# GEGLU kernel re-tiled into sixteen-row blocks: three shared SBUF buffers hold input and output, with a new load, compute and store schedule and new semaphores

A Trainium2 kernel in Tile, reviewed for correctness before it was run.

## The reference

~~~python
import numpy as np
from scipy.special import erf
def setup_inputs():
    batch, seq, dim = (32, 512, 2048)
    return {'x': np.random.randn(batch, seq, dim).astype(np.float32)}
def reference(x: np.ndarray) -> np.ndarray:
    half_dim = x.shape[-1] // 2
    x1, x2 = (x[..., :half_dim].copy(), x[..., half_dim:].copy())
    gelu_x1 = 0.5 * x1 * (1 + erf(x1 / np.sqrt(2)))
    return (gelu_x1 * x2).astype(np.float32)
import numpy as _np_drawn
_drawn = setup_inputs
def setup_inputs():
    _np_drawn.random.seed(182683824)
    return _drawn()
~~~

## The kernel before

This version passed the check below.

~~~python
from contextlib import ExitStack
import concourse.bass as bass
import concourse.tile as tile
from concourse import bass_utils, mybir
from concourse._compat import with_exitstack
GELU = mybir.ActivationFunctionType.Gelu
@with_exitstack
def kernel_body(
    ctx: ExitStack,
    tc: tile.TileContext,
    x: bass.AP,
    out: bass.AP,
):
    nc = tc.nc
    P = nc.NUM_PARTITIONS
    x_flat = x.flatten_outer_dims()
    out_flat = out.flatten_outer_dims()
    n_rows, dim = x_flat.shape
    half = dim // 2
    R = 8
    x_t = x_flat.rearrange("(n p r) d -> n p r d", p=P, r=R)
    o_t = out_flat.rearrange("(n p r) d -> n p r d", p=P, r=R)
    n_tiles = x_t.shape[0]
    x_bufs = [nc.alloc_sbuf_tensor(f"x{k}_tile", [P, R, dim], x.dtype) for k in range(2)]
    o_bufs = [nc.alloc_sbuf_tensor(f"o{k}_tile", [P, R, half], out.dtype) for k in range(2)]
    first = [nc.alloc_semaphore(f"first{j}") for j in range(2)]
    ready = [nc.alloc_semaphore(f"ready{k}") for k in range(2)]
    gelu_done = nc.alloc_semaphore("gelu_done")
    mul_done = nc.alloc_semaphore("mul_done")
    tail_stored = nc.alloc_semaphore("tail_stored")
    n = {sem.name: 0 for sem in [*first, *ready, gelu_done, mul_done, tail_stored]}
    def counted(ins, sem, by):
        ins.then_inc(sem, by)
        n[sem.name] += by
    def load(i, rows, sem, queue=nc.sync):
        ins = queue.dma_start(out=x_bufs[i % 2][:, rows, :], in_=x_t[i][:, rows, :])
        counted(ins, sem, 16)
        return ins
    def store(queue, i, rows, sem):
        queue.wait_ge(mul_done, n[mul_done.name])
        counted(
            queue.dma_start(out=o_t[i][:, rows, :], in_=o_bufs[i % 2][:, rows, :]), sem, 16
        )
    for ins in (
        load(0, slice(0, 4), first[0]),
        load(0, slice(4, 8), first[1], nc.scalar),
        load(1, slice(0, 8), ready[1]),
    ):
        tc.no_tile_sem_insts.add(ins.ins.name)
    tc.close()
    tc.compile()
    for i in range(n_tiles):
        k = i % 2
        last = i == n_tiles - 1
        pieces = i == 0 or last
        steps = ((0, 2), (2, 4), (4, 8)) if pieces else ((0, 5), (5, 8))
        for lo, hi in steps:
            rows = slice(lo, hi)
            if i == 0 and lo % 4 == 0:
                nc.scalar.wait_ge(first[lo // 4], 16)
            elif lo == 0:
                nc.scalar.wait_ge(ready[k], n[ready[k].name])
            counted(
                nc.scalar.activation(
                    out=o_bufs[k][:, rows, :], in_=x_bufs[k][:, rows, :half], func=GELU
                ),
                gelu_done,
                1,
            )
            nc.vector.wait_ge(gelu_done, n[gelu_done.name])
            counted(
                nc.vector.tensor_mul(
                    out=o_bufs[k][:, rows, :],
                    in0=o_bufs[k][:, rows, :],
                    in1=x_bufs[k][:, rows, half:],
                ),
                mul_done,
                1,
            )
            if pieces and hi % 4 == 0:
                if last:
                    store(nc.sync, i, slice(hi - 4, hi), tail_stored)
                else:
                    store(nc.scalar, i, slice(hi - 4, hi), ready[k])
        if not pieces:
            if i == n_tiles - 2:
                store(nc.sync, i, slice(0, R), tail_stored)
            else:
                store(nc.scalar, i, slice(0, R), ready[k])
        if i + 2 < n_tiles:
            nc.sync.wait_ge(mul_done, n[mul_done.name])
            load(i + 2, slice(0, R), ready[k])
    nc.scalar.drain()
    for sem in (*first, *ready):
        nc.scalar.sem_clear(sem)
    nc.vector.drain()
    nc.vector.sem_clear(gelu_done)
    nc.sync.sem_clear(mul_done)
    nc.sync.wait_ge(tail_stored, n[tail_stored.name]).then_inc(
        tail_stored, -n[tail_stored.name]
    )
_INS = ['x']
_OUTS = [((32, 512, 1024), 'float32')]
def kernel(**inputs):
    import numpy as _np
    import concourse.bacc as _bacc
    import concourse.tile as _tile
    from concourse import mybir as _mybir
    from concourse.bass_utils import run_bass_kernel_spmd as _run
    nc = _bacc.Bacc("TRN2", target_bir_lowering=False, num_devices=1)
    arrays, args = {}, []
    for name in _INS:
        a = _np.ascontiguousarray(inputs[name])
        if a.dtype.kind in "iu":
            a = a.astype(_np.int64)
        arrays[f"in_{name}_dram"] = a
        args.append(nc.dram_tensor(f"in_{name}_dram", a.shape, _mybir.dt.from_np(a.dtype), kind="ExternalInput").ap())
    for i, (shape, dtype) in enumerate(_OUTS):
        dt = _mybir.dt.from_np(_np.dtype(dtype))
        args.append(nc.dram_tensor(f"out_{i}_dram", shape, dt, kind="ExternalOutput").ap())
    with _tile.TileContext(nc) as tc:
        kernel_body(tc, *args)
    r = _run(nc, [arrays], core_ids=[0])
    got = tuple(r.results[0][f"out_{i}_dram"] for i in range(len(_OUTS)))
    return got[0]
~~~

## The change

The kernel computes gelu(x1) * x2 with two alternating buffers for the first eight rows of each sixteen-row block and one buffer for the other eight. The separate output buffers go away: the even half is activated in place and its products are packed into slots 0 to 7. The odd half's results then go into the freed slots 8 to 15. Each block except the last leaves in one store of 64 KiB per partition, and the next loads start as soon as a buffer is free.

~~~diff
--- before.py
+++ after.py
@@ -17,82 +17,86 @@
     out_flat = out.flatten_outer_dims()
     n_rows, dim = x_flat.shape
     half = dim // 2
     R = 8
-    x_t = x_flat.rearrange("(n p r) d -> n p r d", p=P, r=R)
-    o_t = out_flat.rearrange("(n p r) d -> n p r d", p=P, r=R)
-    n_tiles = x_t.shape[0]
-    x_bufs = [nc.alloc_sbuf_tensor(f"x{k}_tile", [P, R, dim], x.dtype) for k in range(2)]
-    o_bufs = [nc.alloc_sbuf_tensor(f"o{k}_tile", [P, R, half], out.dtype) for k in range(2)]
-    first = [nc.alloc_semaphore(f"first{j}") for j in range(2)]
-    ready = [nc.alloc_semaphore(f"ready{k}") for k in range(2)]
+    B = 2 * R
+    x_t = x_flat.rearrange("(n p r) d -> n p r d", p=P, r=B)
+    o_t = out_flat.rearrange("(n p r) d -> n p r d", p=P, r=B)
+    n_blocks = x_t.shape[0]
+    bufs = [nc.alloc_sbuf_tensor(f"x{k}_tile", [P, B, half], x.dtype) for k in range(3)]
+    odd = bufs[1]
+    even_ready = [nc.alloc_semaphore(f"even_ready{k}") for k in range(2)]
+    odd_ready = nc.alloc_semaphore("odd_ready")
     gelu_done = nc.alloc_semaphore("gelu_done")
     mul_done = nc.alloc_semaphore("mul_done")
     tail_stored = nc.alloc_semaphore("tail_stored")
-    n = {sem.name: 0 for sem in [*first, *ready, gelu_done, mul_done, tail_stored]}
+    n = {sem.name: 0 for sem in [*even_ready, odd_ready, gelu_done, mul_done, tail_stored]}
     def counted(ins, sem, by):
         ins.then_inc(sem, by)
         n[sem.name] += by
-    def load(i, rows, sem, queue=nc.sync):
-        ins = queue.dma_start(out=x_bufs[i % 2][:, rows, :], in_=x_t[i][:, rows, :])
+    def even(i):
+        return bufs[2 * (i % 2)]
+    def load(buf, i, first_row, sem):
+        ins = nc.sync.dma_start(
+            out=buf[:].rearrange("p (r two) h -> p r (two h)", two=2),
+            in_=x_t[i][:, first_row : first_row + R, :],
+        )
         counted(ins, sem, 16)
         return ins
-    def store(queue, i, rows, sem):
+    def load_even(i):
+        return load(even(i), i, 0, even_ready[i % 2])
+    def load_odd(i):
+        return load(odd, i, R, odd_ready)
+    def store(queue, i, lo, hi, sem):
         queue.wait_ge(mul_done, n[mul_done.name])
+        counted(queue.dma_start(out=o_t[i][:, lo:hi, :], in_=even(i)[:, lo:hi, :]), sem, 16)
+    def compute(x_buf, gelu_buf, gelu_slots, out_buf, out_slots, lo, hi):
         counted(
-            queue.dma_start(out=o_t[i][:, rows, :], in_=o_bufs[i % 2][:, rows, :]), sem, 16
+            nc.scalar.activation(
+                out=gelu_buf[:, gelu_slots, :], in_=x_buf[:, 2 * lo : 2 * hi : 2, :], func=GELU
+            ),
+            gelu_done,
+            1,
         )
-    for ins in (
-        load(0, slice(0, 4), first[0]),
-        load(0, slice(4, 8), first[1], nc.scalar),
-        load(1, slice(0, 8), ready[1]),
-    ):
+        nc.vector.wait_ge(gelu_done, n[gelu_done.name])
+        counted(
+            nc.vector.tensor_mul(
+                out=out_buf[:, out_slots, :],
+                in0=gelu_buf[:, gelu_slots, :],
+                in1=x_buf[:, 2 * lo + 1 : 2 * hi : 2, :],
+            ),
+            mul_done,
+            1,
+        )
+    for ins in (load_even(0), load_odd(0), load_even(1)):
         tc.no_tile_sem_insts.add(ins.ins.name)
     tc.close()
     tc.compile()
-    for i in range(n_tiles):
-        k = i % 2
-        last = i == n_tiles - 1
-        pieces = i == 0 or last
-        steps = ((0, 2), (2, 4), (4, 8)) if pieces else ((0, 5), (5, 8))
-        for lo, hi in steps:
-            rows = slice(lo, hi)
-            if i == 0 and lo % 4 == 0:
-                nc.scalar.wait_ge(first[lo // 4], 16)
-            elif lo == 0:
-                nc.scalar.wait_ge(ready[k], n[ready[k].name])
-            counted(
-                nc.scalar.activation(
-                    out=o_bufs[k][:, rows, :], in_=x_bufs[k][:, rows, :half], func=GELU
-                ),
-                gelu_done,
-                1,
-            )
-            nc.vector.wait_ge(gelu_done, n[gelu_done.name])
-            counted(
-                nc.vector.tensor_mul(
-                    out=o_bufs[k][:, rows, :],
-                    in0=o_bufs[k][:, rows, :],
-                    in1=x_bufs[k][:, rows, half:],
-                ),
-                mul_done,
-                1,
-            )
-            if pieces and hi % 4 == 0:
-                if last:
-                    store(nc.sync, i, slice(hi - 4, hi), tail_stored)
-                else:
-                    store(nc.scalar, i, slice(hi - 4, hi), ready[k])
-        if not pieces:
-            if i == n_tiles - 2:
-                store(nc.sync, i, slice(0, R), tail_stored)
-            else:
-                store(nc.scalar, i, slice(0, R), ready[k])
-        if i + 2 < n_tiles:
+    for i in range(n_blocks):
+        buf = even(i)
+        last = i == n_blocks - 1
+        ready = even_ready[i % 2]
+        nc.scalar.wait_ge(ready, n[ready.name])
+        for lo, hi in ((0, 4), (4, 8)):
+            compute(buf, buf, slice(2 * lo, 2 * hi, 2), buf, slice(lo, hi), lo, hi)
+        if last:
+            store(nc.sync, i, 0, R, tail_stored)
+        nc.scalar.wait_ge(mul_done, n[mul_done.name])
+        nc.scalar.wait_ge(odd_ready, n[odd_ready.name])
+        for lo, hi in ((0, 2), (2, 4), (4, 6), (6, 8)) if last else ((0, 4), (4, 8)):
+            out_slots = slice(R + lo, R + hi)
+            compute(odd, buf, out_slots, buf, out_slots, lo, hi)
+            if last and hi % 4 == 0:
+                store(nc.sync, i, R + hi - 4, R + hi, tail_stored)
+        if not last:
             nc.sync.wait_ge(mul_done, n[mul_done.name])
-            load(i + 2, slice(0, R), ready[k])
+            load_odd(i + 1)
+            store(nc.scalar, i, 0, B, ready)
+            if i + 2 < n_blocks:
+                nc.sync.wait_ge(ready, n[ready.name])
+                load_even(i + 2)
     nc.scalar.drain()
-    for sem in (*first, *ready):
+    for sem in (*even_ready, odd_ready):
         nc.scalar.sem_clear(sem)
     nc.vector.drain()
     nc.vector.sem_clear(gelu_done)
     nc.sync.sem_clear(mul_done)
~~~

## The check

The check is the build for the chip, then a run in the instruction-level simulator with its race detector on. The run must end, and the outputs must be finite and agree with the reference within bounds. The ways it can end:

A. it passes
B. a data race: two accesses to the same memory (SBUF, PSUM or DRAM) that nothing orders, a PSUM bank conflict among them
C. a semaphore race: a wait that different increments can meet, or an increment or clear that is not ordered with a wait and can change what the wait sees
D. deadlock or hang: instructions wait on each other for ever, whether the build finds the cycle, the simulator stops, or the run times out
E. NaN or inf turns up in an output or on the way
F. wrong values: finite, but they differ from the reference by more than the check allows
G. a read of memory that was never written or still holds another tile's data, or an access out of bounds
H. the build refuses the kernel: no space, an operand or instruction that the hardware rules do not allow, or a check of the builder such as low-precision accumulation
I. the chip stops the program with an error

## The review, before the run

**Space and shapes.** There are 16384 rows and B = 16, so `n_blocks` is 8. Three buffers of 16 × 1024 fp32 take 192 KiB per partition, the same as before. The load view `"p (r two) h -> p r (two h)"` puts x1 of row r in slot 2r and x2 in slot 2r+1. The slices `2 * lo : 2 * hi : 2` and `2 * lo + 1 : 2 * hi : 2` select matching rows. Even results land in slots 0–7 and odd results in 8–15, which matches `o_t[i]`. Safe.

**Overlap inside one multiply.** The first even multiply reads slots 0,2,4,6 and 1,3,5,7 and writes 0–3. Slot r is written from 2r and 2r+1, so ascending order never overwrites an unread input. An fp32 `tensor_tensor` has no two-port mode (the Trainium skill, "VectorE: DVE Perf Modes"), so the order is ascending.

**Between the two even multiplies.** The second writes slots 4–7, which the first reads. Only `nc.vector.wait_ge(gelu_done, ...)` stands between them, and that does not wait for the first multiply. This is a write after a read on one in-order engine, so it should hold. A detector that demands a semaphore even here would call it a data race.

**Scalar against Vector.** The second GELU touches only slots 8–14, which the first multiply does not use. Odd GELUs overwrite slots 8–15 only after `nc.scalar.wait_ge(mul_done, n[mul_done.name])`. Safe.

**Buffer reuse.** `load_odd(i + 1)` follows a Sync wait for every multiply of block i, and those multiplies cover the GELU reads through `gelu_done`. `load_even(i + 2)` follows `nc.sync.wait_ge(ready, n[ready.name])`, which includes block i's store. Safe.

**Counts.** `even_ready[0]` goes 16 (load 0), 32 (store 0, waited on by Sync), 48 (load 2, waited on by Scalar), and so on to 112 at load 6. `odd_ready` rises by 16 per block and is waited on each time. `mul_done` ends at 7·4 + 6 = 34, and Sync waits for 34 before clearing it. Vector waits for the last `gelu_done` before clearing that. No circular wait appears.

**The end of the kernel, the least trusted place.** At i = 6 the code is still under `if not last`, so it runs `store(nc.scalar, i, 0, B, ready)` with `ready = even_ready[0]`. That takes the expected count from 112 to 128.

The Sync wait is guarded by `if i + 2 < n_blocks`, and 8 < 8 is false. Block 7 waits on `even_ready[1]`, so nobody waits for 128.

Scalar then runs `nc.scalar.drain()` and `nc.scalar.sem_clear(sem)` on `even_ready[0]`. A drain waits for the engine to go idle. The DMA's increments arrive separately, as data lands (the Trainium skill, "DMA: Bandwidth & Descriptors"). The last sixteen increments are therefore unordered with the clear.

The final Sync wait covers only `tail_stored`, which block 6's store does not increment. The older code sent the store of `n_tiles - 2` to `tail_stored`, which closed exactly this gap.

Simulated timing may let the 8 MiB store finish during block 7, but no line orders the two. If the increments land late, the semaphore keeps a nonzero value after the clear, and the kernel's end does not wait for that output.

**Other clears.** `even_ready[1]` last rises with load 7, which Scalar waits for. The earlier Sync waits on both even semaphores precede loads that Scalar waits for. `odd_ready` is fully waited on.

**Numerics.** The same GELU and fp32 multiply as before; every slot is loaded before it is read.

Chances: A 0.17, B 0.18, C 0.56, D 0.02, E 0.01, F 0.02, G 0.01, H 0.02, I 0.01.

Forecast: C

## The result

The version failed with a data race.

~~~text
RaceCondition: Single-core race (core 0)
WRITE(x0_tile) without proper synchronization with prior op READ(x0_tile) which is DVE instruction #1, but this WRITE is only synchronized with DVE instructions through #0.
Prior Instruction I-89 : DVE TensorTensor wait:S[gelu_done]>=1 out=[dt.float32@x0_tile_set:[[16384, 128], [1, 4096]]] in=[dt.float32@x0_tile_set:[[16384, 128], [2048, 4], [1, 1024]], dt.float32@x0_tile_set+1024:[[16384, 128], [2048, 4], [1, 1024]]] op=AluOpType.mult  update:S[mul_done]++1
Current Instruction I-92 : DVE TensorTensor wait:S[gelu_done]>=2 out=[dt.float32@x0_tile_set+4096:[[16384, 128], [1, 4096]]] in=[dt.float32@x0_tile_set+8192:[[16384, 128], [2048, 4], [1, 1024]], dt.float32@x0_tile_set+9216:[[16384, 128], [2048, 4], [1, 1024]]] op=AluOpType.mult  update:S[mul_done]++1
~~~

## The repair

A later version passed the same check. Against the failing version:

~~~diff
--- before.py
+++ after.py
@@ -76,8 +76,7 @@
         last = i == n_blocks - 1
         ready = even_ready[i % 2]
         nc.scalar.wait_ge(ready, n[ready.name])
-        for lo, hi in ((0, 4), (4, 8)):
-            compute(buf, buf, slice(2 * lo, 2 * hi, 2), buf, slice(lo, hi), lo, hi)
+        compute(buf, buf, slice(0, B, 2), buf, slice(0, R), 0, R)
         if last:
             store(nc.sync, i, 0, R, tail_stored)
         nc.scalar.wait_ge(mul_done, n[mul_done.name])
@@ -90,7 +89,7 @@
         if not last:
             nc.sync.wait_ge(mul_done, n[mul_done.name])
             load_odd(i + 1)
-            store(nc.scalar, i, 0, B, ready)
+            store(nc.scalar, i, 0, B, ready if i + 2 < n_blocks else tail_stored)
             if i + 2 < n_blocks:
                 nc.sync.wait_ge(ready, n[ready.name])
                 load_even(i + 2)
~~~

## Which parts matter

Each of these was run through the same check:

- only the part of the repair at lines 79 to 80 (from `for lo, hi in ((0, 4), (4, 8)):`) of the failing version: failed with a semaphore race ("SemaphoreRace: Activation (I-235) clears semaphore 100:even_ready0 from 128 to 0 but is not ordered after these increments of it, which may then land after it: /   Activation (I-209) (incremented it to 128)")
- only the part of the repair at lines 93 to 93 (from `store(nc.scalar, i, 0, B, ready)`) of the failing version: failed with a data race, as before

## Why

**The fault.** The even half of a block is computed in place by two calls:

`for lo, hi in ((0, 4), (4, 8)):`
`compute(buf, buf, slice(2 * lo, 2 * hi, 2), buf, slice(lo, hi), lo, hi)`

The input row r sits in slots 2r and 2r+1, and its product goes to slot r. The first multiply reads slots 0 to 7 and writes slots 0 to 3. The second reads slots 8 to 15 and writes slots 4 to 7. So the second multiply writes slots that the first one reads.

The only wait in front of a multiply is `nc.vector.wait_ge(gelu_done, n[gelu_done.name])`. The second multiply therefore waits for the second GELU. That GELU follows the first on Scalar, and no wait on `mul_done` stands between them. Nothing the second multiply waits on implies that the first has finished. Only their place in the same Vector queue orders them.

**How the message arises.** The first `counted` activation raises the expected `gelu_done` to 1 and the next raises it to 2. Both belong to the loop above at i = 0, where `even(0)` is `bufs[0]`, named `x0_tile`. This fits `wait:S[gelu_done]>=1` on I-89 and `wait:S[gelu_done]>=2` on I-92.

One slot is 1024 elements. I-89 reads from offsets 0 and 1024 with step 2048 and count 4, which is slots 0 to 7. I-92 writes 4096 elements from `x0_tile_set+4096`, which is slots 4 to 7. The overlap is exactly those four slots. The message says the write is ordered with DVE instructions only through #0, while the read is #1.

**The repair at lines 79 to 80.** One `compute` over rows 0 to 8 replaces the loop. There is now one GELU and one multiply, so the pair of unordered instructions no longer exists. This is a cure for that pair.

Inside the single multiply, row r writes slot r. Slot r was read at row r // 2, which is never later than r, so ascending order is safe. The Trainium skill's "VectorE: DVE Perf Modes" page lists fp32 `tensor_tensor` at one element per cycle only, so no second port starts half-way through.

**The repair at line 93.** It has nothing to do with the reported message: alone, it failed with a data race as before. It removes a second fault.

In the failing version `even_ready[0]` receives four loads and four stores, 8 × 16 = 128. The last store, at i = 6, has no waiter, because `if i + 2 < n_blocks:` is false there. Scalar then clears the semaphore after `nc.scalar.drain()`. With only lines 79 to 80 repaired, the check reported exactly this: the clear "from 128 to 0" was not ordered after the increment to 128.

The repair sends that store to `tail_stored`. `even_ready[0]` then ends at 112, which Scalar waits for at i = 6. `tail_stored` reaches 64, which Sync waits for at the end. Both parts are needed to pass.

**Not settled.** The runs do not show whether the first fault ever changed a value. A `nc.vector.wait_ge(mul_done, ...)` before the second multiply should also order the pair, at the cost of a stall. That was not run.

## On a chip

What is shown does not settle whether the reported race does harm: the skill's VectorE page measures stale same-engine reads after writes, not a write overtaking an earlier read. By the code, if Vector streams the two multiplies one after the other, each shared element is overwritten at least 2048 elements after it is read, so harm looks unlikely. That rests on arithmetic over the slots, not on a run.

## The review in hindsight

The review found the failing pair and described it correctly: "The second writes slots 4–7, which the first reads." It even added that a strict detector "would call it a data race". The step that went wrong is the weight given next: after "This is a write after a read on one in-order engine, so it should hold." B got 0.18 against 0.56 for C, though nothing shown says that the race detector accepts queue order.

The version before the change gave no such support. Its multiplies touched disjoint rows, and reuse of a buffer went through `mul_done`, so its pass never tested overlapping accesses ordered by the Vector queue alone. The VectorE page's warning that the DRAIN does not make a same-engine read-after-write safe, though about another kind of hazard, was a reason for more weight on B.

Order mattered too. The pair sits in the first block, while the clear chosen for C comes at the end of the kernel, so with both faults present the pair could be expected to surface first, as it did.

The semaphore fault itself was real. The count from 112 to 128 and the missing waiter match the message from the run with only lines 79 to 80 repaired.

## What to carry to other kernels

When a kernel with hand-placed semaphores starts packing results into the buffer it reads from, list the slots each instruction reads and writes and compare neighbours on the same engine. Here the check did not accept queue order between a Vector read and a later overlapping Vector write, so look for a semaphore wait that carries the order. Merging the two into one instruction, as the repair did, needs its own check of read order against write order: by the VectorE page, a one-source op in a two-port mode does not run in one ascending pass and can overwrite inputs it has not yet read. When a loop's last trips skip a wait, also look for an increment left with no waiter before a clear. With two suspected faults, the forecast should weigh which one executes first.
